# A change to a kernel

A Trainium2 kernel in raw Bass. Each change is traced through the code before it is run; then its result is given, and at the end why.

## The inputs

From the reference program:

~~~python
D_MODEL = 1024
BATCH = 1
SEQ = 256
DEPTH = 1
A_HEADS = 8
A_KV_HEADS = 2
A_HEAD_DIM = 64
IDX_HEADS = 8
IDX_DIM = 64
TOPK_MAX = 256
B_HEADS = 8
B_HEAD_DIM = 64
A_WIDTH = A_HEADS * A_HEAD_DIM
B_WIDTH = B_HEADS * B_HEAD_DIM
MIX_WIDTH = A_WIDTH + B_WIDTH
A_KV_WIDTH = A_KV_HEADS * A_HEAD_DIM
IDX_Q_WIDTH = IDX_HEADS * IDX_DIM
IN_SPLITS = (A_WIDTH, A_KV_WIDTH, A_KV_WIDTH, IDX_Q_WIDTH, IDX_DIM, IDX_HEADS,
             B_WIDTH, B_WIDTH, B_WIDTH, B_HEADS)
IN_COLS = sum(IN_SPLITS)
Q_BLOCK = 128
N_GROUPS = 4
EXPERTS_PER_GROUP = 8
N_EXPERTS = N_GROUPS * EXPERTS_PER_GROUP
TOPK_EXPERT = 2
D_FF_EXPERT = D_MODEL // 4
N_MOD = 6
EPS = 1e-6
HG_HEADS = 4
HG_KDIM = 128
HG_VDIM = 128
HG_WIDTH = HG_HEADS * HG_KDIM
CHUNK = 32
LRU_WIDTH = 512
LRU_BLOCKS = 8
LRU_BLOCK_DIM = LRU_WIDTH // LRU_BLOCKS
CONV_WIDTH = 4
LRU_C = 8.0
D_MIX = HG_WIDTH + LRU_WIDTH
D_IN = 4 * HG_WIDTH + 2 * LRU_WIDTH
D_FF = -(-8 * D_MODEL // (3 * 256)) * 256
def setup_inputs(seed=0):
    out = dict(first_inputs(seed))
    for name, value in second_inputs(seed + 1).items():
        if name != "x":
            out[name + "_2"] = value
    return out
def setup_inputs(seed=0):
    import zlib
    import numpy as np
    out = dict(_drawn_inputs(seed))
    spreads = {}
    factors = {'g_mix': 2.753,
     'g_out_a': 8.0,
     'g_out_b': 8.0,
     'g_ffn': 7.174,
     'b_group': 8.0,
     'b_router': 8.0,
     'g_final': 15.637,
     'mix_norm_w_2': 3.579,
     'hg_norm_w_2': 24.143,
     'lru_ba_2': 55.975,
     'lru_bx_2': 40.81,
     'ffn_norm_w_2': 13.013,
     'final_norm_w_2': 7.468,
     'conv_b_2': 5.985}
    for name, (base, spread) in spreads.items():
        noise = np.random.default_rng([zlib.crc32(name.encode()), seed]).standard_normal(out[name].shape)
        drawn = base * np.exp(spread * noise) if base else spread * noise
        out[name] = __import__('jax').numpy.asarray(drawn.astype(out[name].dtype))
    for name, factor in factors.items():
        out[name] = (out[name] * factor).astype(out[name].dtype)
    return out
~~~

## The kernel

This version passes the check below. Parts that the changes do not touch are left out, as marked.

~~~python
from contextlib import ExitStack
import concourse.bass as bass
from concourse import mybir
F32 = mybir.dt.float32
I32 = mybir.dt.int32
U32 = mybir.dt.uint32
ALU = mybir.AluOpType
ACT = mybir.ActivationFunctionType
AX = mybir.AxisListType
ENG = mybir.EngineType
P = 128
L = 256
BLK = L // P
D = 1024
KT = D // P
EPS = 1e-6
# ... lines 17 to 20 left out
IN_COLS = 2896
AQ, AK, AV, IQ, IK, IW, BQ, BK, BV, BF = 0, 512, 640, 768, 1280, 1344, 1352, 1864, 2376, 2888
GROUPS, PER_GROUP = 4, 8
EXPERTS = GROUPS * PER_GROUP
FE = 256
PAIRS = 2 * L
WIN = 64
WINDOWS = PAIRS // WIN
TEAMS = EXPERTS // 2
# ... lines 30 to 35 left out
D_FF = 2816
# ... lines 37 to 40 left out
SLOTS = 4
SLOT_F = KT * 776
ADA_FIRST = 2 * D
ADA_HALF = D
# ... lines 45 to 47 left out
Q = 32
IN_WIDTH = (584, 520, 512, 512, 768)
IN_UNITS = (5, 9, 13, 17, 23)
FFN_STEP = 3
# ... lines 52 to 54 left out
HOMES = SLOTS + 2
LATE = ([("expert", e, 4 if e % HOMES == HOMES - 1 else 2) for e in range(EXPERTS)]
        + [("in2", c, 2) for c in range(4)]
        + [("out2", c, 1) for c in range(2)] + [("ffn", c, 2) for c in range(FFN_N)]
        + [("down", c, 1) for c in range(DOWN_N)])
NUMBER = {(kind, c): n for n, (kind, c, _) in enumerate(LATE)}
ADA0_OWN = ("scale 0", "scale 3", "scale 5", "scale 7", "shift 5")
# ... lines 62 to 67 stand in the diff
SQUARED = {2: 0, 4: 2, 6: 4}
# ... lines 69 to 81 left out
DOWN_THERE = {e: 16 * (e // HOMES + 1) for e in range(EXPERTS)}
JOINED = (0, 1, 4, 5, 2, 3, 6, 7)
LAST_IN = [max(e for e in range(EXPERTS) if e % HOMES == s) for s in range(SLOTS)]
PA_ROWS = {}
PB_ROWS = {}
# ... lines 87 to 95 left out
N_CONST, N_PAR_A, N_PAR, N_WR = 11, 5, 16, 5
# ... lines 97 to 103 left out
def build(nc, x, c, w_ada, b_ada, g_mix, w_in, b_forget, g_out_a, g_out_b, w_out, g_ffn, w_group,
# ... lines 105 to 107 left out
    with ExitStack() as ctx:
        def sb(name, shape, dt=F32):
            return ctx.enter_context(nc.sbuf_tensor(name, shape, dt))
        def sem(name):
            return ctx.enter_context(nc.semaphore(name))
        ring = sb("ring", [P, SLOTS, SLOT_F])
        xT = sb("xT", [P, KT, L])
        hs = sb("hs", [P, 2, KT, L])
        hT, sq = hs[:, 0], hs[:, 1]
        mixT = sb("mixT", [P, KT, L])
        tok = sb("tok", [P, BLK, D])
        ident = sb("ident", [P, P])
# ... lines 120 to 123 left out
        mod = sb("mod", [P, 48])
        gains = sb("gains", [P, 2, KT])
        silu_c = sb("silu_c", [P, KT])
        rstd = sb("rstd", [P, 2, L])
# ... lines 128 to 132 left out
        def cut(at, *shape):
            n = 1
            for s in shape:
                n *= s
            v = arena[:, at:at + n]
            if len(shape) == 2:
                v = v.rearrange("p (a b) -> p a b", b=shape[1])
            if len(shape) == 3:
                v = v.rearrange("p (a b c) -> p a b c", b=shape[1], c=shape[2])
            return v
        qA = cut(0, 4, L)
        qI = cut(1024, 4, L)
# ... lines 145 to 147 left out
        kI = cut(4352, L)
        kA_swap = cut(14240, L)
        kI_up = cut(15008, L)
# ... lines 151 to 177 left out
        far_down = cut(5632, 2, D)
        tok_gate_up = tok[:].rearrange("p g (k n) -> p g k n", n=FE)
        far_gate_up = cut(11264, 2, KT // 2, FE)
        y_sb = rstd[:].rearrange("p a t -> p (a t)")
# ... lines 182 to 195 stand in the diff
        col_no = cut(13600, PAIRS)
# ... lines 197 to 200 left out
        brow = sb("brow", [1, 8 + ROUTE_COLS])
# ... lines 202 to 223 left out
        sqf = sq.rearrange("p k t -> p (k t)")
# ... lines 225 to 230 stand in the diff
        h_raw = tokf.rearrange("p (k t) -> p k t", k=KT)
# ... lines 232 to 288 left out
        ps = ctx.enter_context(nc.psum_tensor("ps", [P, 8, 512], F32))
        arrived = [sem(f"arrived{i}") for i in range(HOMES)]
        down_there = [sem(f"down_there{i}") for i in range(HOMES)]
        chunk_used = sem("chunk_used")
        ada0_there = {g: sem("ada0_" + g.replace(" ", "_")) for g in ADA0_OWN}
        in0_first, ident_ready, silu_b_ready = sem("in0_first"), sem("ident_ready"), sem("silu_b_ready")
        tok_rstd_ready, xn_ready = sem("tok_rstd_ready"), sem("xn_ready")
        ada_pool_ready = sem("ada_pool_ready")
# ... lines 297 to 302 stand in the diff
        pool_step, dve_step, act_step = sem("pool_step"), sem("dve_step"), sem("act_step")
        par_tr, par_taken = sem("par_tr"), sem("par_taken")
        xT_tr, xT_ready = sem("xT_tr"), sem("xT_ready")
        silu_c_ready, ada_done, mod_ready = sem("silu_c_ready"), sem("ada_done"), sem("mod_ready")
# ... lines 307 to 312 left out
        tile_ready, tile_taken = sem("tile_ready"), sem("tile_taken")
# ... lines 314 to 327 left out
        k_moved = sem("k_moved")
        pad_ready = sem("pad_ready")
        windows_copied, rows_found = sem("windows_copied"), sem("rows_found")
# ... lines 331 to 337 stand in the diff
        u2_done, u2_taken = sem("u2_done"), sem("u2_taken")
# ... lines 339 to 362 left out
        def weights(kind, c, k, n):
            return ring[:, SLOT[kind, c], 0:k * n].rearrange("p (k n) -> p k n", n=n)
# ... lines 365 to 371 left out
        def expert_down(e):
            h = e % HOMES
            if h < SLOTS:
                return ring[:, h, 2 * KT * FE:3 * KT * FE].rearrange("p (k n) -> p k n", n=D)
            return mix_down if h == SLOTS else far_down
        @block.sync
        def _(sp):
# ... lines 379 to 383 left out
            def load_ada(c):
                sp.dma_start(weights("ada", c, KT, ada_width(c)), ada_d[:, :, ADA_AT[c]:ADA_AT[c + 1]]
                             ).then_inc(arrived[SLOT["ada", c]], 16)
            def load_in(c, *parts):
                w, at = weights("in", c, KT, IN_WIDTH[c]), 0
                for lo, hi in parts:
                    sp.dma_start(w[:, :, at:at + hi - lo], in_d[:, :, lo:hi]).then_inc(arrived[SLOT["in", c]], 16)
                    at += hi - lo
            def load_out(c):
                sp.dma_start(weights("out", c, KT, 512),
# ... lines 394 to 427 stand in the diff
            gate_d = w_gate[0].rearrange("e (p k) f -> p e (k f)", k=KT)
            up_d = w_up[0].rearrange("e (p k) f -> p e (k f)", k=KT)
            down_d = w_down[0].rearrange("e (k p) d -> p e k d", p=P)
            def load_half(e, g):
                src = gate_d if g == 0 else up_d
                if e % HOMES < SLOTS:
                    dst = ring[:, e % HOMES, g * KT * FE:(g + 1) * KT * FE]
                else:
                    dst = hs[:, g].rearrange("p k t -> p (k t)")
                sp.dma_start(dst, src[:, e, :]).then_inc(arrived[e % HOMES], 16)
            def load_quarter(e, g, far):
                src = gate_d if g == 0 else up_d
                dst = far_gate_up[:, g].rearrange("p k n -> p (k n)") if far else tok[:, g, :]
                sp.dma_start(dst, src[:, e, D:2 * D] if far else src[:, e, 0:D]).then_inc(arrived[SLOTS + 1], 16)
            def load_gate_up(e):
                for g in range(2):
                    if e % HOMES <= SLOTS:
                        load_half(e, g)
# ... lines 446 to 461 stand in the diff
            load_gate_up(2)
# ... lines 463 to 479 left out
            sp.wait_ge(gather_done, 1 + KT)
# ... lines 481 to 492 stand in the diff
            in2 = w_in_2[0].rearrange("(k p) n -> p k n", p=P)
            for ch, parts in enumerate([[(2048, 2560), (512, 768)], [(768, 1024), (0, 512)],
# ... lines 495 to 497 left out
                w, at = weights("in2", ch, KT, 768), 0
                for lo, hi in parts:
                    sp.dma_start(w[:, :, at:at + hi - lo], in2[:, :, lo:hi]).then_inc(arrived[(n + 2) % SLOTS], 16)
# ... lines 501 to 596 left out
        def _(pe):
            def chunk_there(kind, c):
                pe.wait_ge(arrived[SLOT[kind, c]], ARRIVED[kind, c])
# ... lines 600 to 620 left out
            def ada_tiles(bank, tiles):
                lo = ADA_HALF * (1 - bank)
                for k in tiles:
                    last = quarters(bank, silu_b[:, k, :], ada0_weights(k)[:, lo:lo + ADA_HALF], k == 0, k == KT - 1)
                if k == KT - 1:
                    last.then_inc(ada_rows_done, 1)
            def ada_select(bank):
                pe.wait_ge(row_taken, bank + 1)
                for i in range(2):
                    last = pe.matmul(ps[:, bank, i:KT:2], lhsT=row0[:, bank, i * P:(i + 1) * P], rhs=all_rows,
                                     start=True, stop=True)
                last.then_inc(ada_done, 1)
# ... lines 633 to 636 left out
            pe.wait_ge(ada0_there["scale 3"], 32)
            ada_tiles(0, (3, 4))
            pe.wait_ge(par_taken, 1)
            for b in range(BLK):
                pe.wait_ge(xn_ready, b + 1)
                for k in range(KT):
                    at = (k % 2) * L + b * P
                    pe.transpose(ps[:, 4 + k // 2, at:at + P], xn[:, b, k * P:(k + 1) * P], ident[:])
            pe.wait_ge(ada0_there["scale 5"], 32)
# ... lines 646 to 668 stand in the diff
                pe.wait_ge(ada_pool_ready, c + 1)
# ... lines 670 to 676 stand in the diff
                    pe.matmul(ps[64:P, 7, at.start + 1:at.stop:3], lhsT=row[:, 0:64], rhs=odd_rows, start=True, stop=True)
                    last = pe.matmul(ps[:, 7, at.start + 2:at.stop:3], lhsT=row[:, 64:192], rhs=odd_rows, start=True,
# ... lines 679 to 693 left out
                last.then_inc(ada_done, 1)
            unit = Count()
            def bank_of_unit():
# ... lines 697 to 712 stand in the diff
                    for k in range(KT):
# ... lines 714 to 719 stand in the diff
                last.then_inc(tile_ready, 1)
            def dots(j, done):
                if done:
                    pe.wait_ge(dots_taken, 2 * done)
                for qb, keys, o in ((slice(0, P), slice(0, P), slice(0, P)), (slice(P, L), slice(0, L), slice(P, NK))):
                    for half in range(2):
                        q = slice(64 * half, 64 * half + 64)
                        last = pe.matmul(ps[:, 2 + half, o], lhsT=qI[q, j, qb], rhs=(kI_up if half else kI)[q, keys],
                                         start=True, stop=True)
# ... lines 729 to 761 stand in the diff
            pe.wait_ge(par_taken, 3)
# ... lines 763 to 959 left out
            pe.matmul(ps[:, 7, 64:96], lhsT=ones[:], rhs=R_chosen[:, 1, :], start=False, stop=True,
                      skip_group_check=True).then_inc(rank_done, 1)
            stay_warm(3)
            def gather():
                pe.wait_ge(htr_taken_a, 4)
                for b in range(BLK):
                    pe.wait_ge(pick_ready, b + 1)
                    for j in range(KT):
                        last = pe.matmul(ps[:, j, :], lhsT=tok[:, b, j * P:(j + 1) * P], rhs=pick[:, b, :],
                                         start=b == 0, stop=b == BLK - 1)
                        if b == BLK - 1:
# ... lines 971 to 982 stand in the diff
                                         start=k == 0, stop=k == KT - 1)
                return last
            def turn(u):
                for b in range(BLK):
                    pe.transpose(ps[:, 1, FE + b * P:FE + (b + 1) * P], put[:, u, b].rearrange("p h r -> p (h r)"), ident[:])
                for f in range(2):
                    last = pe.transpose(ps[:, 1, f * P:(f + 1) * P], act_e[:, f * P:(f + 1) * P], ident[:])
                return last
            def down(n, u):
                for h in range(2):
                    pe.wait_ge(down_there[(2 * n + h) % HOMES], DOWN_THERE[2 * n + h])
                for k in range(2):
                    for h in range(2):
                        at = k * P + WIN * h
                        for half in range(2):
                            last = pe.matmul(ps[WIN * half:WIN * (half + 1), 2, :], lhsT=turned[:, u, at:at + WIN],
                                             rhs=expert_down(2 * n + h)[:, k, half * 512:(half + 1) * 512],
                                             start=k == 0 and h == 0, stop=k == 1 and h == 1)
                return last
            def combine(u, tiles):
                for j in tiles:
                    for half in range(2):
                        q, t = slice(WIN * half, WIN * (half + 1)), j + 4 * half
                        last = pe.matmul(ps[:, 4 + t // 2, (t % 2) * L:(t % 2 + 1) * L], lhsT=y_sb[q, j * P:(j + 1) * P],
                                         rhs=turned[q, u, FE:FE + L], start=False, stop=False, skip_group_check=True)
                return last
            def clear_banks():
                pe.wait_ge(gather_taken_a, 4)
                pe.wait_ge(gather_taken_v, 4)
                for j in range(4):
                    pe.matmul(ps[:, 4 + j, 0:8], lhsT=ones[:], rhs=turned[:, 1, 0:8], start=True, stop=False,
                              skip_group_check=True)
# ... lines 1015 to 1069 stand in the diff
                    u = unit2.up() - 1
# ... lines 1071 to 1075 left out
                def features2(ch, lo):
                    w = weights("in2", ch, KT, 768)
                    product(bank2()[:, 0:L], lambda k: w[:, k, lo:lo + P], lambda k: hT[:, k, :]).then_inc(u2_done, 1)
# ... lines 1079 to 1258 left out
            with pe.If(too_many < 1):
                gather()
                weights_there(0)
# ... lines 1262 to 1284 stand in the diff
                        gate_up(team, 0).then_inc(gu_done, 1)
                        pe.wait_ge(act_ready, n + 2)
                        turn(0).then_inc(turn_done, 1)
                        pe.wait_ge(turn_taken, n + 1)
                        down(team, 0).then_inc(w_y_done, 1)
                        pe.wait_ge(y_taken, n + 2)
                        combine(0, range(4)).then_inc(w_comb_done, 1)
                    pe.wait_ge(w_comb_done, (team + 1) * WINDOWS)
# ... lines 1293 to 1297 left out
        def _(act):
# ... lines 1299 to 1320 left out
            act.activation(tok_std, tok_ssq, ACT.Sqrt, scale=1.0 / D, bias=EPS).then_inc(std_ready, 1)
            act.wait_ge(tok_rstd_ready, 1)
            for b in range(BLK):
                act.activation(xn[:, b, :], tok[:, b, :], ACT.Copy, scale=tok_std[:, b:b + 1]).then_inc(xn_ready, 1)
            for q in range(3):
# ... lines 1326 to 1337 stand in the diff
            act.dma_start(brow[0:1, 0:8], b_forget).then_inc(par_there, 16)
            unit = Count()
# ... lines 1340 to 1346 stand in the diff
                act.wait_ge(dots_ready, done + 1)
                for half in range(2):
                    if done:
# ... lines 1350 to 1373 stand in the diff
                    act.wait_ge(tile_ready, u + 1)
                    act.activation(forget[:, 0, 8 * b:8 * b + 8], ps[:, u % 2, 252:260], ACT.Copy).then_inc(bf_taken, 1)
                    take(vB[:, b, 260:512], lambda o: o[:, 0:252])
# ... lines 1377 to 1386 stand in the diff
            act.activation(forget[:, 1, :], forget[:, 1, :], ACT.Ln, bias=1.0).then_inc(forget_ln, 1)
            take_values(1, 0)
            def softmax(p):
                for half in range(2):
# ... lines 1391 to 1394 left out
                    act.activation(prob[:, half, 0:P], logit[:, half, 0:P], ACT.Exp,
                                   bias=neg_max[:, n, 0:1], accum_out=p_sum[:, n, 0:1]).then_inc(act_step, 1)
# ... lines 1397 to 1485 left out
            def team_act(n, u, fast):
                act.wait_ge(gu_done, n + 1)
                if fast:
                    act.sem_inc(gate_up_used, 1)
# ... lines 1490 to 1507 stand in the diff
                    act.activation(h_raw[:, k, :], xT[:, k, :], ACT.Copy, scale=gains[:, 0, k:k + 1]).then_inc(raw_ready, 1)
                for half in range(2):
                    tiles = slice(4 * half, 4 * half + 4)
                    act.activation(sq[:, tiles, :], xT[:, tiles, :], ACT.Square).then_inc(sq_ready, 1)
                act.wait_ge(ssq_ready, SSQ[3])
                act.activation(rstd[:, 1, :], ps[:, 5, 0:L], ACT.Sqrt, scale=1.0 / D, bias=EPS * EPS).then_inc(std_ready, 1)
# ... lines 1514 to 1615 left out
        def _(ve):
            step = Count()
            def own(k=1):
                ve.wait_ge(dve_step, step.up(k))
# ... lines 1620 to 1639 left out
            ve.tensor_copy(silu_b, silu_c[:].unsqueeze(2).broadcast_to([P, KT, Q])).then_inc(silu_b_ready, 1)
# ... lines 1641 to 1645 left out
            ve.wait_ge(ada_done, 1)
            ve.tensor_tensor(mod[:, 8:16], ps[:, 0, 0:KT], parA[:, b_lo + 8:b_lo + 16], ALU.add).then_inc(dve_step, 1)
# ... lines 1648 to 1662 stand in the diff
                    own()
# ... lines 1664 to 1666 left out
                    ve.tensor_reduce(p16, ident[:].rearrange("p (k a) -> p a k", a=16), AX.X, ALU.add).then_inc(dve_step, 1)
# ... lines 1668 to 1930 left out
            pair_shape = [P, BLK, 2, WIN]
# ... lines 1932 to 1934 left out
            def rows_weighted(n):
                return ve.tensor_tensor(put_two, put_two,
                                        w_all[:, :, 2 * n:2 * n + 2].unsqueeze(3).broadcast_to(pair_shape), ALU.mult)
# ... lines 1938 to 1953 stand in the diff
                ve.tensor_copy(y_sb, ps[:, 2, :]).then_inc(y_taken, 1)
            def load(lo, n):
# ... lines 1956 to 1962 stand in the diff
            ve.wait_ge(windows_ready, 2)
            ve.wait_ge(pad_ready, 5)
            ve.sem_inc(y_taken, 1)
# ... lines 1966 to 2161 left out
            with ve.If(too_many < 1):
                ve.sem_inc(windows_copied, 1)
                take_gathered((1, 3, 5))
                copy_window(0, starts[0], slice(0, FIRST_TILES)).then_inc(first_windows, 1)
                take_gathered((7,))
                copy_window(0, starts[0], slice(FIRST_TILES, KT)).then_inc(first_windows, 1)
                for n in range(TEAMS):
                    ve.wait_ge(silu_done, n + 1)
                    ve.scalar_tensor_tensor(act_e, act_g, own_rows[:, 0, n:n + 1], ps[:, 0, FE:2 * FE], ALU.mult, ALU.mult
                                            ).then_inc(act_ready, 1)
                    if n + 1 < TEAMS:
# ... lines 2173 to 2181 stand in the diff
                take_gathered((1, 3, 5, 7))
                for team in range(TEAMS):
                    with ve.Fori(0, WINDOWS) as w:
                        n = w + team * WINDOWS
                        copy_window(0, load(w * TEAMS + team, 1)[0])
                        rows_equal(team, col_no[:, bass.ds(w * WIN, WIN)]).then_inc(rows_found, 1)
                        ve.wait_ge(rows_found, n * 3 + 1)
                        rows_weighted(team).then_inc(rows_found, 1)
# ... lines 2190 to 2220 left out
~~~

## The check

Each version is built for the chip and then run in the instruction-level simulator with its race detector on. The run must end, and the outputs must be finite and agree with the reference within bounds. A version can fail by a data race, a semaphore race, a deadlock, NaN or inf, wrong values, a read of memory that it has not written, or a refusal by the build. The simulator fills memory that was never written with NaN and refuses most reads of bytes that still belong to an earlier tile.

## Change 1, to the kernel above

~~~diff
--- before.py
+++ after.py
@@ -62,6 +62,8 @@
 XT_BANK = (2, 3, 1, 5)
 STD = {"tok": 1, "b": 2, "a": 3, 3: 4, 2: 5, 4: 6, 6: 7}
 SSQ = {"b": 1, "a": 2, 3: 3, 2: 4, 4: 5, 6: 6}
+UNIT_BANKS = (0, 2, 0, 2, 0)
+FIX_COLS = (slice(0, 128), slice(128, 328), slice(328, 456), slice(456, 584))
 SUMS = {"b": 1, "a": 2, "g": 3, "x": 4, "ffn": 5, "out": 6}
 SIGMOID = {"f": 1, "q": 2, "gelu": 3, "g": 4}
 FOR_ACT = {"last_diff": 1, "half_power": 2, "gelu_in": 3}
@@ -182,14 +184,9 @@
         act_g = cut(7680, FE)
         act_e = cut(7936, FE)
         put = cut(8192, 2 * BLK, 2, WIN).rearrange("p (u b) h r -> p u b h r", u=2)
-        put_two = cut(14240, BLK, 2, WIN)
+        put_two = cut(8704, BLK, 2, WIN)
         own_rows = sb("own_rows", [P, WINDOWS, TEAMS])[:]
         turned = cut(10240, 2, 512)
-        put_both = cut(8192, 2 * BLK, 3, WIN).rearrange("p (u b) h r -> p u b h r", u=2)
-        act_turned = cut(10240, 2, FE)
-        put_turned = ((cut(10752, L), cut(11008, L)), (cut(8960, L), cut(13312, L)))
-        y_low = (cut(9216, 512), rstd[:].rearrange("p a t -> p (a t)"))
-        y_high = (cut(9728, 512), cut(14752, 512))
         rank = sb("rank", [P, BLK, EXPERTS + 2])[:]
         w_all = sb("w_all", [P, BLK, EXPERTS + 2])[:]
         pick = cut(9216, BLK, PAIRS)
@@ -225,6 +222,10 @@
         tokf = tok[:].rearrange("p b d -> p (b d)")
         xn = mixT[:].rearrange("p k t -> p (k t)").rearrange("p (b d) -> p b d", b=BLK)
         row0 = cut(5888, 2, 256)
+        h0 = hs[:, 1]
+        shift_b = cut(8192, KT, Q)
+        fix_row = cut(6272, 200)
+        fix = cut(6480, 5)
         row = tokf[:, 1536:1728]
         even_rows, odd_rows, all_rows = ident[:, 0:P:2 * Q], ident[:, Q:P:2 * Q], ident[:, 0:P:Q]
         out_tmp = cut(8192, 2, 2, L)
@@ -297,6 +298,7 @@
         ada_rows_done, row_taken = sem("ada_rows_done"), sem("row_taken")
         h0_a, h0_v = sem("h0_a"), sem("h0_v")
         heads_ready, bf_taken = sem("heads_ready"), sem("bf_taken")
+        fixed = sem("fixed")
         ob_done = sem("ob_done")
         x_there, par_a_there, par_there, wr_there, lru_there = sem("x_there"), sem("par_a_there"), sem("par_there"), sem("wr_there"), sem("lru_there")
         consts_ready = sem("consts_ready")
@@ -331,7 +333,6 @@
         gate_up_used = sem("gate_up_used")
         gu_done, silu_done, act_ready = sem("gu_done"), sem("silu_done"), sem("act_ready")
         turn_done, turn_taken, y_taken = sem("turn_done"), sem("turn_taken"), sem("y_taken")
-        put_done, put_taken, last_halves = sem("put_done"), sem("put_taken"), sem("last_halves")
         w_y_done, w_comb_done = sem("w_y_done"), sem("w_comb_done")
         comb_done, comb_taken = sem("comb_done"), sem("comb_taken")
         gate_scaled, up_scaled = sem("gate_scaled"), sem("up_scaled")
@@ -394,34 +395,36 @@
                              w_out[0].rearrange("(k p) n -> p k n", p=P)[:, :, c * 512:c * 512 + 512]
                              ).then_inc(arrived[SLOT["out", c]], 16)
             sp.dma_start(tok[:], x[0].rearrange("(b p) d -> p b d", p=P)).then_inc(x_there, 16)
-            for part, lo in (("scale", ADA_HALF), ("shift", 0)):
+            w = weights("in", 0, KT, IN_WIDTH[0])
+            def load_ada0(part, lo):
                 for k in range(KT):
                     group = f"{part} {0 if k < 3 else 3 if k < 5 else 5 if k < 7 else 7}"
                     there = (ada0_there[group] if group in ada0_there
                              else arrived[{"shift 0": 0, "shift 3": 1, "shift 7": 2}[group]])
                     sp.dma_start(ada0_weights(k)[:, lo:lo + ADA_HALF], ada_d[:, k, lo:lo + ADA_HALF]).then_inc(there, 16)
-            w = weights("in", 0, KT, IN_WIDTH[0])
+            load_ada0("scale", ADA_HALF)
             sp.dma_start(w[:, :, 0:328], in_d[:, :, IQ + 256:BQ]).then_inc(in0_first, 16)
+            load_ada0("shift", 0)
             sp.dma_start(w[:, :, 328:584], in_d[:, :, IQ:IQ + 256]).then_inc(arrived[SLOT["in", 0]], 16)
             sp.wait_ge(ada_rows_done, 2)
+            load_in(1, (BV, IN_COLS))
             load_ada(0)
-            load_in(1, (BV, IN_COLS))
             load_in(2, (BQ, BQ + 256), (BK, BK + 256))
-            sp.wait_ge(ada_rows_done, 3)
+            sp.wait_ge(ada_rows_done, 4)
             load_ada(1)
             sp.wait_ge(tile_ready, IN_UNITS[0])
             load_in(3, (BQ + 256, BK), (BK + 256, BV))
             sp.wait_ge(tile_ready, IN_UNITS[1])
             load_ada(2)
-            sp.wait_ge(ada_rows_done, 4)
+            sp.wait_ge(ada_rows_done, 5)
             load_ada(3)
             sp.wait_ge(tile_ready, IN_UNITS[2])
             load_in(4, (AQ, IQ))
-            sp.wait_ge(ada_rows_done, 5)
+            sp.wait_ge(ada_rows_done, 6)
             load_ada(4)
-            sp.wait_ge(ada_rows_done, 6)
+            sp.wait_ge(ada_rows_done, 7)
             load_ada(5)
-            sp.wait_ge(ada_rows_done, 7)
+            sp.wait_ge(ada_rows_done, 8)
             load_out(0)
             sp.wait_ge(tile_ready, IN_UNITS[3])
             load_out(1)
@@ -446,16 +449,9 @@
                     else:
                         for far in range(2):
                             load_quarter(e, g, far)
-            def load_last_halves(k_half):
-                at = k_half * D
-                for e in (EXPERTS - 2, EXPERTS - 1):
-                    for g, src in enumerate((gate_d, up_d)):
-                        there = last_halves if k_half else arrived[e % HOMES]
-                        sp.dma_start(ring[:, e % HOMES, g * KT * FE + at:g * KT * FE + at + D], src[:, e, at:at + D]
-                                     ).then_inc(there, 16)
             def load_down(e):
                 sp.dma_start(expert_down(e), down_d[:, e, :, :]).then_inc(down_there[e % HOMES], 16)
-            sp.wait_ge(ada_rows_done, 8)
+            sp.wait_ge(ada_rows_done, 9)
             load_gate_up(0)
             load_down(0)
             sp.wait_ge(tile_ready, IN_UNITS[4])
@@ -481,12 +477,8 @@
             load_quarter(5, 1, 0)
             for team in range(HOMES // 2, TEAMS):
                 sp.wait_ge(gate_up_used, team - HOMES // 2 + 1)
-                if team == TEAMS - 1:
-                    for k_half in range(2):
-                        load_last_halves(k_half)
-                else:
-                    for e in (2 * team, 2 * team + 1):
-                        load_gate_up(e)
+                for e in (2 * team, 2 * team + 1):
+                    load_gate_up(e)
                 sp.wait_ge(chunk_used, 2 * (team - HOMES // 2) + 2)
                 for e in (2 * team, 2 * team + 1):
                     load_down(e)
@@ -646,23 +638,37 @@
             ada_tiles(0, (5, 6))
             pe.wait_ge(ada0_there["scale 7"], 16)
             ada_tiles(0, (7,))
-            pe.wait_ge(xT_ready, 3)
-            chunk_there("ada0", 0)
-            ada_tiles(1, (0, 1, 2))
-            chunk_there("ada0", 3)
-            ada_tiles(1, (3, 4))
             ada_select(0)
-            pe.wait_ge(ada0_there["shift 5"], 32)
-            ada_tiles(1, (5, 6))
-            chunk_there("ada0", 7)
-            ada_tiles(1, (7,))
-            ada_select(1)
             pe.wait_ge(consts_ready, N_CONST)
+            def shift_tiles():
+                pe.wait_ge(xT_ready, 3)
+                chunk_there("ada0", 0)
+                ada_tiles(1, (0, 1, 2))
+                chunk_there("ada0", 3)
+                ada_tiles(1, (3, 4))
+                pe.wait_ge(ada0_there["shift 5"], 32)
+                ada_tiles(1, (5, 6))
+                chunk_there("ada0", 7)
+                ada_tiles(1, (7,))
+            def fix_rows():
+                w = weights("in", 0, KT, IN_WIDTH[0])
+                pe.wait_ge(silu_b_ready, 2)
+                for k in range(KT):
+                    for g in range(4):
+                        c = FIX_COLS[g]
+                        last = pe.matmul(ps[Q * g:Q * g + Q, 3, 0:c.stop - c.start], lhsT=shift_b[:, k, :], rhs=w[:, k, c],
+                                         start=k == 0, stop=k == KT - 1, skip_group_check=True)
+                last.then_inc(ada_rows_done, 1)
+            def fix_select():
+                pe.wait_ge(row_taken, 4)
+                pe.matmul(ps[:, 3, 256:260], lhsT=fix_row[:, 0:P], rhs=all_rows, start=True, stop=True)
+                pe.matmul(ps[0:72, 3, 260:261], lhsT=fix_row[Q:2 * Q, P:200], rhs=ident[Q:2 * Q, Q:Q + 1], start=True,
+                          stop=True).then_inc(ada_done, 1)
             def ada_rows(c):
                 w = weights("ada", c, KT, ada_width(c))
                 chunk_there("ada", c)
                 if c:
-                    pe.wait_ge(row_taken, c + 2)
+                    pe.wait_ge(row_taken, c + 4)
                     pe.wait_ge(mod_ready, c + 2)
                 for k in range(PE_K):
                     quarters(7, silu_b[:, k, :], w[:, k, :], k == 0)
@@ -670,7 +676,7 @@
                 quarters(7, ones[:, 0:Q], w[:, PE_K, :], last=True).then_inc(ada_rows_done, 1)
             def ada_cols(c):
                 at = ada_columns(c)[0]
-                pe.wait_ge(row_taken, c + 3)
+                pe.wait_ge(row_taken, c + 5)
                 if ada_width(c) == 6 * P:
                     pe.matmul(ps[:, 7, at.start:at.stop:3], lhsT=row[:, 0:P], rhs=even_rows, start=True, stop=True)
                     pe.matmul(ps[0:64, 7, at.start + 1:at.stop:3], lhsT=row[:, P:192], rhs=even_rows, start=True, stop=True)
@@ -697,16 +703,18 @@
                 u = unit.up() - 1
                 if u >= 2:
                     pe.wait_ge(tile_taken, u - 1)
-                return ps[:, u % 2, :]
-            def features(ch, lo, n=P, first=False):
+                return ps[:, UNIT_BANKS[u] if u < len(UNIT_BANKS) else u % 2, :]
+            def features(ch, lo, n=P, h=hT, first=False, amid=None):
                 w = weights("in", ch, KT, IN_WIDTH[ch])
                 o = bank_of_unit()
                 for k in range(KT):
                     if first:
                         pe.wait_ge(h0_v if k // 2 % 2 else h0_a, k // 4 * 2 + k % 2 + 1)
-                    last = pe.matmul(o[0:n, 0:L], lhsT=w[:, k, lo:lo + n], rhs=hT[:, k, :], start=k == 0, stop=k == KT - 1)
+                    last = pe.matmul(o[0:n, 0:L], lhsT=w[:, k, lo:lo + n], rhs=h[:, k, :], start=k == 0, stop=k == KT - 1)
+                    if k == 1 and amid:
+                        amid()
                 last.then_inc(tile_ready, 1)
-            def tokens(ch, lo, n, blocks, forget_at=None):
+            def tokens(ch, lo, n, blocks, forget_at=None, amid=None):
                 w = weights("in", ch, KT, IN_WIDTH[ch])
                 o = bank_of_unit()
                 for i, b in enumerate(blocks):
@@ -714,6 +722,8 @@
                         last = pe.matmul(o[:, i * n:(i + 1) * n], lhsT=hT[:, k, b * P:(b + 1) * P],
                                          rhs=w[:, k, lo:lo + n], start=k == 0,
                                          stop=k == KT - 1 and forget_at is None)
+                        if k == KT // 2 - 1 and amid:
+                            amid()
                 if forget_at is not None:
                     last = pe.matmul(o[:, forget_at:forget_at + 8], lhsT=ones[0:1, :], rhs=brow[0:1, 0:8],
                                      start=False, stop=True)
@@ -729,33 +739,33 @@
                 last.then_inc(dots_ready, 1)
             chunk_q = IN_WIDTH[0] - 256
             pe.wait_ge(in0_first, 16)
-            features(0, 256, 72, first=True)
-            features(0, 0)
-            features(0, P)
-            pe.wait_ge(tile_taken, 1)
+            features(0, 256, 72, h=h0, first=True)
+            features(0, 0, h=h0)
+            features(0, P, h=h0)
+            shift_tiles()
+            chunk_there("in", 0)
+            features(0, chunk_q, h=h0, amid=lambda: ada_select(1))
+            fix_rows()
+            features(0, chunk_q + P, h=h0, amid=fix_select)
+            chunk_there("in", 1)
+            pe.wait_ge(h0_v, 4 + KT)
+            pe.wait_ge(par_there, 16 * N_PAR)
+            tokens(1, 260, 260, (0,), 252)
+            pe.wait_ge(fixed, 1)
             for b in range(BLK):
                 last = pe.transpose(ps[:, 6, 8 * b:8 * b + 8], kI[64:72, b * P:(b + 1) * P], ident[64:72, 64:72])
             last.then_inc(par_tr, 1)
-            chunk_there("in", 0)
-            features(0, chunk_q)
             pe.wait_ge(k_moved, 16)
-            pe.wait_ge(tile_taken, 3)
+            pe.wait_ge(fixed, 5)
             dots(2, 0)
-            features(0, chunk_q + P)
-            dots(3, 1)
-            pe.wait_ge(par_there, 16 * N_PAR)
             pe.wait_ge(par_taken, 2)
             pe.transpose(ps[:, 6, 384:384 + PB_N], mixT[0:PB_N, 0, 0:P], ident[0:PB_N, 0:PB_N]).then_inc(par_tr, 1)
-            pe.wait_ge(tile_taken, 5)
+            tokens(1, 260, 260, (1,), 252, amid=lambda: dots(3, 1))
             dots(0, 2)
-            chunk_there("in", 1)
-            tokens(1, 260, 260, (0,), 252)
-            dots(1, 3)
-            tokens(1, 260, 260, (1,), 252)
+            tokens(1, 0, 260, (0,), amid=lambda: dots(1, 3))
             ada_rows(0)
-            tokens(1, 0, 260, (0,))
+            tokens(1, 0, 260, (1,))
             ada_cols(0)
-            tokens(1, 0, 260, (1,))
             chunk_there("in", 2)
             features(2, 256)
             pe.wait_ge(log_f_ready, 1)
@@ -971,12 +981,10 @@
                             last.then_inc(gather_done, 1)
                     if b == 0:
                         last.then_inc(gather_done, 1)
-            def gate_up(n, u, first=False, late=False):
+            def gate_up(n, u, first=False):
                 for k in range(KT):
                     if first and k in (0, FIRST_TILES):
                         pe.wait_ge(first_windows, 1 if k == 0 else 2)
-                    if late and k == KT // 2:
-                        last_halves_there()
                     for h in range(2):
                         last = pe.matmul(ps[WIN * h:WIN * (h + 1), 0, :].rearrange("p (g n) -> p g n", g=2),
                                          lhsT=xw[:, u, k, :], rhs=expert_gate_up(2 * n + h, k),
@@ -1015,55 +1023,18 @@
             def weights_there(n):
                 for e in (2 * n, 2 * n + 1):
                     pe.wait_ge(arrived[e % HOMES], ARRIVED["expert", e])
-            def last_halves_there():
-                pe.wait_ge(last_halves, 64)
-            def turn_act(n):
-                for f in range(2):
-                    last = pe.transpose(ps[:, 1, f * P:(f + 1) * P], act_e[:, f * P:(f + 1) * P], ident[:])
-                last.then_inc(turn_done, 1)
-            def turn_puts(m):
-                for high in range(2):
-                    for b in range(BLK):
-                        last = pe.transpose(ps[:, 3, high * L + b * P:high * L + (b + 1) * P],
-                                            put_both[:, m % 2, b, high:high + 2, :].rearrange("p h r -> p (h r)"), ident[:])
-                last.then_inc(put_done, 1)
-            def down_joined(n):
+            def next_team(n):
                 u = n % 2
-                for h in range(2):
-                    pe.wait_ge(down_there[(2 * n + h) % HOMES], DOWN_THERE[2 * n + h])
-                for h in range(2):
-                    for k in range(2):
-                        at = k * P + WIN * h
-                        for half in range(2):
-                            lo = (half ^ u) * 512
-                            last = pe.matmul(ps[WIN * half:WIN * (half + 1), 2, :], lhsT=act_turned[:, u, at:at + WIN],
-                                             rhs=expert_down(2 * n + h)[:, k, lo:lo + 512],
-                                             start=k == 0 and h == 0, stop=k == 1 and h == 1)
-                last.then_inc(chunk_used, 2)
-            def combine_joined(m, tiles):
-                for t in tiles:
-                    y, p = (y_high if t // 4 else y_low)[m % 2], put_turned[m % 2][t // 4]
-                    last = pe.matmul(ps[:, 4 + t // 2, (t % 2) * L:(t % 2 + 1) * L], lhsT=y[:, (t % 4) * P:(t % 4 + 1) * P],
-                                     rhs=p, start=False, stop=False, skip_group_check=True)
-                return last
-            def next_team(n):
-                u, m = n % 2, n // 2
                 pe.wait_ge(windows_copied, n + 1)
                 weights_there(n)
-                gate_up(n, u, late=n == TEAMS - 1).then_inc(gu_done, 1)
-                if u:
-                    turn_puts(m)
-                else:
-                    pe.wait_ge(y_taken, 2 * n + 1)
-                    pe.wait_ge(put_taken, m)
-                    combine_joined(m - 1, JOINED[0:3])
+                gate_up(n, u).then_inc(gu_done, 1)
+                pe.wait_ge(y_taken, n + 1)
+                combine(1 - u, (0, 1))
                 pe.wait_ge(act_ready, n + 2)
-                turn_act(n)
-                if n > 1:
-                    combine_joined(m - 1, JOINED[5:8] if u else JOINED[3:5])
-                pe.wait_ge(y_taken, 2 * n + 1)
+                turn(u).then_inc(turn_done, 1)
+                combine(1 - u, (2, 3))
                 pe.wait_ge(turn_taken, n + 1)
-                down_joined(n)
+                down(n, u).then_inc(chunk_used, 2)
             def second_block():
                 unit2 = Count()
                 def bank2():
@@ -1262,23 +1233,22 @@
                 gate_up(0, 0, first=True).then_inc(gu_done, 1)
                 clear_banks()
                 pe.wait_ge(act_ready, 2)
-                turn_act(0)
+                turn(0).then_inc(turn_done, 1)
                 pe.wait_ge(turn_taken, 1)
-                down_joined(0)
+                down(0, 0).then_inc(chunk_used, 2)
                 for n in range(1, TEAMS):
                     next_team(n)
-                pe.wait_ge(y_taken, 2 * TEAMS + 1)
-                pe.wait_ge(put_taken, TEAMS // 2)
-                for half in range(2):
-                    combine_joined(TEAMS // 2 - 1, JOINED[4 * half:4 * half + 4]).then_inc(comb_done, 2)
+                pe.wait_ge(y_taken, TEAMS + 1)
+                for j in range(4):
+                    last = combine((TEAMS - 1) % 2, (j,))
+                    if j % 2:
+                        last.then_inc(comb_done, 2)
                 second_block()
             with pe.Else():
                 gather()
                 clear_banks()
                 for team in range(TEAMS):
                     weights_there(team)
-                    if team == TEAMS - 1:
-                        last_halves_there()
                     with pe.Fori(0, WINDOWS) as w:
                         n = w + team * WINDOWS
                         pe.wait_ge(windows_copied, n + 1)
@@ -1326,12 +1296,13 @@
                 act.wait_ge(xT_tr, q + 1)
                 act.activation(xT[:, 2 * q:2 * q + 2, :], ps[:, XT_BANK[q], :].rearrange("p (k t) -> p k t", k=2),
                                ACT.Copy).then_inc(xT_ready, 1)
-            for bank in range(2):
+            def take_ada0_row(bank):
                 act.wait_ge(ada_rows_done, bank + 1)
                 act.activation(row0[:, bank, :], ps[:, bank, 0:256], ACT.Copy).then_inc(row_taken, 1)
-            act.wait_ge(mod_ready, 2)
+            take_ada0_row(0)
+            act.wait_ge(mod_ready, 1)
             for k in (0, 1, 4, 5):
-                act.activation(hT[:, k, :], ps[:, 4 + k // 2, (k % 2) * L:(k % 2 + 1) * L], ACT.Identity, bias=mod[:, k:k + 1],
+                act.activation(h0[:, k, :], ps[:, 4 + k // 2, (k % 2) * L:(k % 2 + 1) * L], ACT.Copy,
                                scale=gains[:, 0, k:k + 1]).then_inc(h0_a, 1)
             load_par_b(("g_out_a", g_out_a[0]), ("g_out_b", g_out_b[0]), ("mix2", mix_norm_w_2[0]),
                        ("ffn2", ffn_norm_w_2[0]), ("final2", final_norm_w_2))
@@ -1340,7 +1311,8 @@
             def take(dst, src, scale=1.0):
                 u = unit.up() - 1
                 act.wait_ge(tile_ready, u + 1)
-                act.activation(dst, src(ps[:, u % 2, :]), ACT.Copy, scale=scale).then_inc(tile_taken, 1)
+                o = ps[:, UNIT_BANKS[u] if u < len(UNIT_BANKS) else u % 2, :]
+                act.activation(dst, src(o), ACT.Copy, scale=scale).then_inc(tile_taken, 1)
             def whole(o):
                 return o[:, 0:L]
             def relu_dots(j, done):
@@ -1350,24 +1322,25 @@
                         act.wait_ge(score_raw, 2 * (2 * (done - 1) + half + 1))
                     act.activation(relu[:, half, :], ps[:, 2 + half, 0:NK], ACT.Relu).then_inc(dots_taken, 1)
             def take_row(c):
-                act.wait_ge(ada_rows_done, c + 3)
+                act.wait_ge(ada_rows_done, c + 4)
                 act.activation(row[:, 0:ada_width(c) // 4], ps[:, 7, 0:ada_width(c) // 4], ACT.Copy).then_inc(row_taken, 1)
             take(kI[0:72, :], lambda o: o[0:72, 0:L])
-            act.wait_ge(tile_taken, 1)
-            act.dma_start(kI_up[64:128, :], kI[0:64, :]).then_inc(k_moved, 16)
             load_par_b(("lb0", hg_lb_2[0]), ("lb1", hg_lb_2[1]), ("hg_norm", hg_norm_w_2[0]))
             take(qI[:, 2, :], whole)
             load_par_b(("conv_w", conv_w_2[0].rearrange("w n -> (w n)")), ("conv_b", conv_b_2[0]), ("lru_ba", lru_ba_2[0]))
             take(qI[:, 3, :], whole)
+            take_ada0_row(1)
             load_par_b(("lru_bx", lru_bx_2[0]), ("lru_a", lru_a_2[0]))
             act.dma_start(brow[0:1, 8:8 + GROUPS], b_group).then_inc(par_there, 16)
             act.dma_start(brow[0:1, 8 + GROUP_COLS:8 + ROUTE_COLS], b_router.rearrange("o g e -> o (g e)")
                           ).then_inc(par_there, 16)
             take(qI[:, 0, :], whole)
-            relu_dots(2, 0)
+            act.wait_ge(ada_rows_done, 3)
+            act.activation(fix_row[:, 0:P], ps[:, 3, 0:P], ACT.Copy).then_inc(row_taken, 1)
+            act.activation(fix_row[Q:2 * Q, P:200], ps[Q:2 * Q, 3, P:200], ACT.Copy).then_inc(row_taken, 1)
             take(qI[:, 1, :], whole)
-            relu_dots(3, 1)
-            relu_dots(0, 2)
+            act.wait_ge(fixed, 1)
+            act.dma_start(kI_up[64:128, :], kI[0:64, :]).then_inc(k_moved, 16)
             def take_values(b, half):
                 u = unit.n
                 if half:
@@ -1377,10 +1350,13 @@
                 else:
                     take(vB[:, b, 0:260], lambda o: o[:, 0:260])
             take_values(0, 1)
+            relu_dots(2, 0)
+            relu_dots(3, 1)
+            take_values(1, 1)
+            relu_dots(0, 2)
             relu_dots(1, 3)
-            take_values(1, 1)
+            take_values(0, 0)
             take_row(0)
-            take_values(0, 0)
             act.wait_ge(forget_abs, 1)
             act.activation(forget[:, 1, :], forget[:, 1, :], ACT.Exp).then_inc(forget_ln, 1)
             act.wait_ge(forget_ln, 1)
@@ -1490,18 +1466,7 @@
                 act.wait_ge(act_ready, n + 1)
                 act.activation(act_g, ps[:, 0, 0:FE], ACT.Silu).then_inc(silu_done, 1)
                 act.wait_ge(turn_done, n + 1)
-                if not fast:
-                    act.activation(turned[:, u, :], ps[:, 1, :], ACT.Copy).then_inc(turn_taken, 1)
-                    return
-                act.activation(act_turned[:, u, :], ps[:, 1, 0:FE], ACT.Copy).then_inc(turn_taken, 1)
-                m = n // 2
-                if u:
-                    act.wait_ge(put_done, m + 1)
-                    for high in range(2):
-                        last = act.activation(put_turned[m % 2][high], ps[:, 3, high * L:(high + 1) * L], ACT.Copy)
-                    last.then_inc(put_taken, 1)
-                act.wait_ge(chunk_used, 2 * n + 2)
-                act.activation((y_low if u else y_high)[m % 2][WIN:P], ps[WIN:P, 2, :], ACT.Copy).then_inc(y_taken, 1)
+                act.activation(turned[:, u, :], ps[:, 1, :], ACT.Copy).then_inc(turn_taken, 1)
             def second_block():
                 for n, k in enumerate(JOINED):
                     act.wait_ge(comb_taken, n + 1)
@@ -1648,15 +1613,29 @@
             own()
             ve.scalar_tensor_tensor(gains[:, 0, :], mod[:, 8:16], 1.0, par(parA, PA_ROWS, "g_mix"), ALU.add,
                                     ALU.mult).then_inc(mod_ready, 1)
+            ve.wait_ge(mod_ready, 1)
+            for k in (2, 3, 6, 7):
+                ve.tensor_scalar(h0[:, k, :], ps[:, 4 + k // 2, (k % 2) * L:(k % 2 + 1) * L], gains[:, 0, k:k + 1], None,
+                                 ALU.mult).then_inc(h0_v, 1)
             ve.wait_ge(ada_done, 2)
             ve.tensor_tensor(mod[:, 0:8], ps[:, 1, 0:KT], parA[:, b_lo:b_lo + 8], ALU.add).then_inc(mod_ready, 1)
             ve.wait_ge(mod_ready, 2)
-            for k in (2, 3, 6, 7):
-                ve.tensor_scalar(hT[:, k, :], ps[:, 4 + k // 2, (k % 2) * L:(k % 2 + 1) * L], gains[:, 0, k:k + 1], mod[:, k:k + 1], ALU.mult,
-                                 ALU.add).then_inc(h0_v, 1)
+            ve.tensor_copy(shift_b, mod[:, 0:KT].unsqueeze(2).broadcast_to([P, KT, Q])).then_inc(silu_b_ready, 1)
+            ve.wait_ge(h0_a, 4)
+            ve.wait_ge(h0_v, 4)
+            for k in range(KT):
+                ve.tensor_scalar(hT[:, k, :], h0[:, k, :], mod[:, k:k + 1], None, ALU.add).then_inc(h0_v, 1)
+            ve.wait_ge(ada_done, 3)
+            ve.tensor_copy(fix[:, 0:4], ps[:, 3, 256:260]).then_inc(dve_step, 1)
+            ve.tensor_copy(fix[0:72, 4:5], ps[0:72, 3, 260:261]).then_inc(dve_step, 1)
+            own(2)
+            for n, (dst, col) in enumerate(((kI[0:72, :], fix[0:72, 4:5]), (qI[:, 2, :], fix[:, 0:1]), (qI[:, 3, :], fix[:, 1:2]),
+                                            (qI[:, 0, :], fix[:, 2:3]), (qI[:, 1, :], fix[:, 3:4]))):
+                ve.wait_ge(tile_taken, n + 1)
+                ve.tensor_scalar(dst, dst, col, None, ALU.add).then_inc(fixed, 1)
             def add_bias(c):
                 at, m = ada_columns(c)
-                ve.wait_ge(ada_done, c + 3)
+                ve.wait_ge(ada_done, c + 4)
                 if c == 3:
                     ve.wait_ge(par_there, 16 * N_PAR)
                     ve.memset(brow[0:1, 8 + GROUPS:8 + GROUP_COLS], 0.0).then_inc(dve_step, 1)
@@ -1938,16 +1917,12 @@
             def rows_added(u):
                 return ve.tensor_tensor(put[:, u], put_two[:, :, 0, :].unsqueeze(2).broadcast_to(pair_shape),
                                         put_two[:, :, 1, :].unsqueeze(2).broadcast_to(pair_shape), ALU.add)
-            def put_rows_joined(n):
+            def put_rows(n):
                 rows_equal(n, col_no[:, 0:WIN]).then_inc(dve_step, 1)
                 own()
                 rows_weighted(n).then_inc(dve_step, 1)
                 own()
-                mine = put_both[:, n // 2 % 2]
-                if n % 2:
-                    return ve.tensor_tensor(mine[:, :, 1, :], put_two[:, :, 0, :], put_two[:, :, 1, :], ALU.add)
-                return ve.tensor_tensor(mine[:, :, 0:3:2, :], put_two[:, :, 0, :].unsqueeze(2).broadcast_to(pair_shape),
-                                        put_two[:, :, 1, :].unsqueeze(2).broadcast_to(pair_shape), ALU.add)
+                return rows_added(n % 2)
             def copy_window(u, at, tiles=slice(0, KT)):
                 return ve.tensor_copy(xw[:, u, tiles, :], xsT[:, tiles, bass.ds(at, WIN)])
             def result():
@@ -1956,7 +1931,7 @@
                 return nc.values_load_multi_w_load_instructions(
                     wins_i[:].rearrange("o w e -> o (w e)")[0:1, bass.ds(lo, n)], engines=(ENG.DVE,), min_val=0,
                     max_val=PAIRS)[1]
-            put_rows_joined(0).then_inc(dve_step, 1)
+            put_rows(0).then_inc(dve_step, 1)
             too_many = ve.value_load(flag_i[0:1, 0:1], min_val=0, max_val=1)
             starts = load(0, 2)
             own()
@@ -2173,9 +2148,9 @@
                         if (n + 1) % 2 == 0:
                             starts = load(n + 1, 2)
                         copy_window((n + 1) % 2, starts[(n + 1) % 2])
-                        put_rows_joined(n + 1).then_inc(windows_copied, 1)
+                        put_rows(n + 1).then_inc(windows_copied, 1)
                     ve.wait_ge(chunk_used, 2 * n + 2)
-                    ve.tensor_copy((y_high if n % 2 else y_low)[n // 2 % 2][0:WIN], ps[0:WIN, 2, :]).then_inc(y_taken, 1)
+                    result()
                 joined_steps = step.n
                 second_block()
             with ve.Else():
~~~

### Trace

1. Diff in order.
   - `UNIT_BANKS`, `FIX_COLS` are new. `put_two` moves to 8704; joined put, turned and y buffers go.
   - `h0 = hs[:, 1]`, `shift_b` (8192), `fix_row` (6272) and `fix` (6480) are new, with semaphore `fixed`. `put_done`, `put_taken` and `last_halves` go.
   - SP: in0's first part loads before shift; `ada_rows_done` waits rise by one; the last expert team loads normally.
   - PE: scale selection first, index products on unshifted `h0`, then shift rows, `fix_rows`, `fix_select`; two of the four `dots` run inside `tokens`. Expert teams use `turn`, `down`, `combine` each.
   - ACT: h0 copies, new take order, fix rows. DVE: h0, `shift_b`, hT, five fixes, `put_rows`, `result`.

2. Row counters. `ada_rows_done`: scale 1, shift 2, fix 3, `ada_rows(c)` c+4. `take_row` waits c+4; SP waits 4, 5, 6, 7, 8, 9 for c=0..5. `row_taken`: row0 gives 1 and 2, fix gives 3 and 4, `take_row(c)` gives c+5. `ada_cols` waits c+5; `ada_rows(1)` waits 5. `ada_done`: 1, 2, 3, then c+4, as `add_bias` waits. `mod_ready` is still c+3 after column c. All agree.

3. Is bank 2 free for unit 1, before the `xT_ready` 3 wait? xT q=0 used bank 2. ACT issues the three xT copies, then `take_ada0_row(0)`; PE's `ada_select(0)` waits for `row_taken` 1. ScalarE is strict FIFO by the Trainium skill's TensorE page, and that row copy completes after the xT copies. Closed. Bank 3 in `fix_rows` lies behind `xT_ready` 3.

4. Unit banks: 0, 2, 0, 2, 0, then 1, 0, 1, 0. Unit 0 in bank 0 needs DVE's read of `ps[:, 0, 0:KT]` finished: the first matmul waits `h0_a` 1, ACT waited `mod_ready` 1, which follows that read. Unit 2 waits `tile_taken` 1, unit 3 waits 2, unit 4 waits 3. Unit 5 in bank 1 follows DVE's shift read, because `fix_rows` waited `silu_b_ready` 2. Unit 6 (bank 0) waits 5; unit 7 waits 6. ACT's `take` uses the same table, and `take_values` with u=5, 6 reads `u % 2`, matching.

5. h0 production: k=0,1,4,5 on ACT from banks 4 and 6; k=2,3,6,7 on DVE from banks 5 and 7. PE waits for k=0..7: a1, a2, v1, v2, a3, a4, v3, v4. These match. The xn transposes precede `ada_select(0)` on PE, so both readers have them. hT waits `h0_a` 4, `h0_v` 4, then raises `h0_v` to 12; PE waits `4 + KT` = 12 before tokens. Any earlier users of `hs[:, 1]` would be in omitted lines.

6. Shift rows: could PE and ACT deadlock? PE finishes unit 2, shift tiles (count 2), then unit 3 with `ada_select(1)` after k=1, waiting `row_taken` 2. ACT has takes 0, 1, 2 and then the row: all satisfiable. DVE gets `ada_done` 2, writes mod, waits `mod_ready` 2, writes `shift_b`. PE runs `fix_rows`; ACT takes unit 3, waits 3, writes both fix parts. Unit 4 waits `tile_taken` 3, then `fix_select` waits 4. No cycle.

7. Does `fix_row` overlap row0? row0 is 5888..6400, `fix_row` 6272..6472: yes, 128 columns of row0 bank 1. ACT writes `fix_row` only after `ada_rows_done` 3, and PE issued `ada_select(1)` earlier; matmuls complete in program order. Ordered. `fix` at 6480..6485 is clear of both.

8. Values. Weight columns are qI2 0:128, qI3 128:256, kI and heads 256:328, qI0 328:456, qI1 456:584. `FIX_COLS` puts these in quadrants 0..3, the second 200 wide. Per the Trainium skill's PSUM page, first_mm clears bank × quadrant, so four groups with separate starts coexist. `all_rows` picks partitions 0, 32, 64, 96, giving `fix` 0..3 for qI2, qI3, qI0, qI1. The second product uses rows 32:64, columns 128:200, giving kI's 72 values. The DVE list uses 4, 0, 1, 2, 3 with kI, qI2, qI3, qI0, qI1, and `tile_taken` 1..5 follows that take order. The unshifted product plus shift times W equals the old one.

9. `fix_row` bytes read: `[:, 0:P]` and `[Q:2*Q, P:200]` are exactly those written. `fix[0:72, 4:5]` is written, and `own(2)` covers two increments.

10. kI: the `kI_up` DMA waits `fixed` 1 on ACT; PE waits `fixed` 1 before the head transpose, and `k_moved` and `fixed` 5 before `dots`. By then banks 2 and 3 have no reader: unit 3 was taken and DVE copied the fix.

11. Interleaving of dots. PE: unit 5, dots(2), unit 6 with dots(3) amid, dots(0), unit 7 with dots(1) amid, ada rows, unit 8. ACT: unit 5, relu 2, relu 3, unit 6, relu 0, relu 1, unit 7, row 0. dots(3) waits `dots_taken` 2, from relu 2: available. dots(0) waits 4, from relu 3. dots(1) waits 6, and relu 0 follows take of unit 6, already complete on PE. Unit 7 waits `tile_taken` 6 and unit 8 waits 7. Value order matches. `par_taken` 2 and the score steps are omitted; no printed cycle passes through them.

12. SP: in0 in its own chunk is read by `fix_rows` before unit 4 ends, so `tile_ready` 5 guards load_in(3). Loading in 1 before ada 0 changes no count keyed by slot. Experts 30 and 31 now signal two halves each, equal to LATE's 2, as before.

13. Experts: `put` is 8192..8704, `put_two` 8704..8960, `pick` from 9216, `turned` 10240..11264. `y_taken` starts at 1; `result` n gives n+2. PE at n waits n+1. `result(n)` overwrites `y_sb` after chunk_used 2n+2, signalled by down(n), issued after both combines of n-1. At n=1 it waits 2; at 15 it waits 16; the end waits 17.

14. `put[:, (n+1)%2]` rewrite follows `silu_done` n+1, hence gate_up(n), after turn(n-1). `turned[:, u]` is rewritten after turn(n), later than combine(n-2). Combine row tile 0 hits banks 4,5 and row tile 64 banks 6,7, so row tiles never share a bank. The last `comb_done` pair covers tiles 0,1,4,5 then 2,3,6,7, as JOINED demands.

15. Weighing: no fault in printed lines. The riskiest new access is `fix_row` over row0, closed by `act.wait_ge(ada_rows_done, 3)`; next is unit 1 in bank 2, closed by `row_taken` 1. Omitted aliases of `hs[:, 1]`, 8192 and 6400..6485 remain a residual risk. The forecast is a pass.

Verdict before the run: it passes the check (chance of passing: 82 in 100).

### Result

The version passed the check. It also gave the right result on a Trainium2 chip.

## Why change 1 passed

A near version failed with a data race:

~~~text
RaceCondition: Single-core race (core 0)
READ(brow) without proper synchronization with prior op WRITE(brow) that updates par_there to 96, but this READ only waited on par_there >= 0. The prior op is SDMA packets on HWDGE queue of Activation (qActDynamicHW) engines 0 (#10 on engine 0).
Prior Instruction I-5149 : ACT DMACopy out=[dt.float32@brow_set:[[48, 1], [1, 8]]] in=[dt.float32@in_b_forget_set:[[8, 1], [1, 8]]] queue=qActDynamicHW mode=Copy oob_is_err=True cce_op=AluOpType.bypass single_packet=False ant_dge_precooked=True  update:S[par_there]+=16
[cut]
~~~

From that version to this one:

~~~diff
--- before.py
+++ after.py
@@ -750,4 +750,5 @@
             chunk_there("in", 1)
             pe.wait_ge(h0_v, 4 + KT)
+            pe.wait_ge(par_there, 16 * N_PAR)
             tokens(1, 260, 260, (0,), 252)
             pe.wait_ge(fixed, 1)
@@ -758,5 +759,4 @@
             pe.wait_ge(fixed, 5)
             dots(2, 0)
-            pe.wait_ge(par_there, 16 * N_PAR)
             pe.wait_ge(par_taken, 2)
             pe.transpose(ps[:, 6, 384:384 + PB_N], mixT[0:PB_N, 0, 0:P], ident[0:PB_N, 0:PB_N]).then_inc(par_tr, 1)
~~~

The easiest place to break is PE's first bias row. `tokens(1, 260, 260, (0,), 252)` ends with a matmul whose `rhs=brow[0:1, 0:8]`. ACT's queue fills those bytes with `act.dma_start(brow[0:1, 0:8], b_forget)`, which raises `par_there`. The change moves `dots(2, 0)` and the parameter transpose behind this unit. The line `pe.wait_ge(par_there, 16 * N_PAR)` must therefore also stand before the unit, and it does, with value 256. The earlier kernel had the same wait ahead of both token units.

The near version placed the wait after `dots(2, 0)`, so the first `tokens` call ran without it. Its message names the `b_forget` DMA into `brow`, which takes `par_there` to 96, and a READ that waited only for 0. The printed part of the message gives the reader no instruction id, but among the PE instructions that the wait moved across, only that bias matmul reads `brow`.

The deciding rule comes from the message and from the DMA page. A reader of DMA-written bytes must be ordered after that DMA's completion, here by a wait on its completion semaphore. Because `par_there` is shared by many DMAs, waiting for the full total is what makes the arrival certain. No cycle follows in the printed lines: ACT issues its printed `par_there` DMAs before `take(qI[:, 0, :], whole)`, and PE needs that take for unit 5.

The trace in hindsight. The forecast was right. Steps 4 to 11 closed the bank, `fix_row` and counter risks, but none followed `brow` or `par_there`, the wait that the near version shows to be decisive. Step 1 is false in "`ada_rows_done` waits rise by one": SP's waits of 3 to 8 become 4 to 9, while the wait of 2 before `load_in(1, ...)` stays 2. Step 3 draws completion order from "strict FIFO", which the TensorE page gives as queue order only; that is an inference. Step 12's "changes no count keyed by slot" rests on the left-out `SLOT` table, and steps 5, 11 and 15 name left-out lines. The pass leaves the doubts about aliases of `hs[:, 1]`, 8192 and 6400..6485, and about the score steps, without a fault in the check.

To carry over. When a change reorders PE units around existing waits, list every operand of each moved unit, small bias rows included, and confirm that the wait for the DMA that fills it still stands before the first read.
